# A change to a kernel

A Trainium2 kernel in raw Bass. Each change is traced through the code before it is run; then its result is given, and at the end why.

## The inputs

From the reference program:

~~~python
D_MODEL = 1024
BATCH = 1
SEQ = 256
DEPTH = 2
PLE_DIM = 256
HEAD_DIM = 128
MIX_WIDTH = D_MODEL
N_HEADS_A = MIX_WIDTH // (2 * HEAD_DIM)
A_QK_DIM = HEAD_DIM // 2
A_V_DIM = HEAD_DIM
N_HEADS_B = MIX_WIDTH // (2 * HEAD_DIM)
N_HEADS_C = MIX_WIDTH // HEAD_DIM
ROPE_THETA = 500000.0
ROPE_FRACTION = 4
QBLK = 128
DILATED_PATTERNS = ((128, 1), (512, 4), (2048, 16))
FORGET_BIAS_INIT = 2.0
RMS_EPS = 1e-6
N_EVEN = (DEPTH + 1) // 2
N_ODD = DEPTH // 2
A_QK_WIDTH = N_HEADS_A * 2 * A_QK_DIM
A_V_WIDTH = N_HEADS_A * A_V_DIM
B_WIDTH = N_HEADS_B * HEAD_DIM
EVEN_IN = 2 * A_QK_WIDTH + A_V_WIDTH + 3 * B_WIDTH + N_HEADS_B + MIX_WIDTH
ODD_IN = 4 * MIX_WIDTH
GRID_W = 64
CTX_LEN = 256
HEAD_DIM_2 = 64
A_HEADS = (D_MODEL // HEAD_DIM_2) // 2
A_KV_HEADS = 2
A_WIDTH = A_HEADS * HEAD_DIM_2
B_HEADS = (D_MODEL // HEAD_DIM_2) // 2
B_WIDTH_2 = B_HEADS * HEAD_DIM_2
DECAY_LORA = 64
ICLR_LORA = 64
GATE_LORA = 128
C_HEADS = D_MODEL // HEAD_DIM_2
C_KV_HEADS = 4
def setup_inputs(seed=0):
    out = dict(first_inputs(seed))
    for name, value in second_inputs(seed + 1).items():
        if name != "x":
            out[name + "_2"] = value
    return out
def setup_inputs(seed=0):
    import zlib
    import numpy as np
    out = dict(_drawn_inputs(seed))
    spreads = {}
    factors = {'norm_g': 4.308,
     'b_forget': 64.0,
     'qn_a': 8.0,
     'kn_a': 8.0,
     'qn_b': 8.0,
     'kn_b': 8.0,
     'lam_q1': 8.0,
     'lam_q2': 2.767,
     'subln_g': 8.0,
     'qn_c': 8.0,
     'kn_c': 8.0,
     'b_mod_2': 11.476,
     'q_gain_2': 64.0,
     'k_gain_2': 64.0,
     'rwkv_w2_2': 5.659,
     'rwkv_a0_2': 3.381,
     'rwkv_a2_2': 2.744,
     'rwkv_k_k_2': 64.0,
     'rwkv_k_a_2': 59.576,
     'rwkv_gn_w_2': 64.0,
     'rwkv_gn_b_2': 64.0,
     'sink_2': 177.449,
     'ctx_2': 5.187,
     'c_ctx_2': 5.608,
     'ffn_in_2': 4.73,
     'ffn_out_2': 4.756,
     'rwkv_r_k_2': 8.0,
     'odd_w_in_2': 8.0,
     'odd_w_out_2': 8.0}
    for name, (base, spread) in spreads.items():
        noise = np.random.default_rng([zlib.crc32(name.encode()), seed]).standard_normal(out[name].shape)
        drawn = base * np.exp(spread * noise) if base else spread * noise
        out[name] = __import__('jax').numpy.asarray(drawn.astype(out[name].dtype))
    for name, factor in factors.items():
        out[name] = (out[name] * factor).astype(out[name].dtype)
    return out
~~~

## The kernel

This version passes the check below. Parts that the changes do not touch are left out, as marked.

~~~python
from contextlib import ExitStack
import numpy as np
import concourse.bass as bass
from concourse import mybir
ALU = mybir.AluOpType
ACT = mybir.ActivationFunctionType
F32 = mybir.dt.float32
F32R = mybir.dt.float32r
I32 = mybir.dt.int32
AX_X = mybir.AxisListType.X
P = 128
D = 1024
KC = D // P
SEQ = 256
CTX = 256
TOK = SEQ + CTX
COLS = 256
# ... lines 18 to 20 left out
SPLITS = 2
LAST_SPLITS = 5
EARLY = 3
OUT_FIRST = 4
WARM = 9
PAIR_LAG = 2
AHEAD = 3
D_FF = 2816
FFC = D_FF // P
# ... lines 30 to 39 left out
class Unit:
    def __init__(self, scores, parts, outs, dst, bufs, mask=None, mask_at=0, extra=0, minus=False):
        self.scores, self.parts, self.outs, self.dst, self.bufs = scores, parts, outs, dst, bufs
        self.mask, self.mask_at, self.minus = mask, mask_at, minus
        self.width = sum(width for _, _, width, _ in scores)
        self.keys = self.width - extra
# ... lines 46 to 134 left out
    at, out = 0, {}
# ... lines 136 to 139 left out
def schedule(s):
    for layer in range(2):
# ... lines 142 to 146 left out
    s["barrier"]()
    s["norm"]("split", (0, 0), TOK)
    s["ffn"](0, 0, TOK)
    s["barrier"]()
    s["norm"]("mixed", (0, 3), TOK)
    s["blend"](0)
    s["barrier"]()
    s["recurrence"]()
    s["barrier"]()
    s["project_parts"](TOK)
    s["barrier"]()
    s["norm"]("split", (0, 6), TOK)
    s["ffn"](0, 1, TOK)
    s["barrier"]()
    s["norm"]("split", (1, 0), TOK)
    s["ffn"](1, 0, TOK)
    s["barrier"]()
    s["norm"]("mixed", (1, 3), TOK)
# ... lines 165 to 171 stand in the diff
    s["norm"]("final", 0, SEQ)
    s["store"]()
# ... lines 174 to 179 left out
        self.slot, self.taken = 0, 0
# ... lines 181 to 193 left out
    halves = [("v", tile, m, j) for j, tile in enumerate(mixer["v"]) for m in range(2)]
# ... lines 195 to 200 left out
def mixer_order(layer):
    for h in range(32):
# ... lines 203 to 207 left out
        for what, later in (("rope", 12), ("stat", 10), ("root", 11), ("square", 9)):
# ... lines 209 to 211 left out
        if h in UNIT_AFTER[layer]:
            yield "unit", UNIT_AFTER[layer].index(h)
        if h == SILU_AFTER[layer]:
            yield "silu", 0
        yield "products", h
# ... lines 217 to 230 stand in the diff
        evicted = [0, 2, 3, 4, 5, 9, 10, 11, 12]
        places = (("rope", 3), ("stat", 1), ("root", 2), ("square", 0))
        pairs = [6 + n for n in range(12)] + [18, 19, 20]
    else:
        main = [("values", 0)] + [("half", n) for n in range(10)]
# ... lines 236 to 238 left out
    for at, item in enumerate(main + [("none", 0)]):
# ... lines 240 to 245 left out
        for what, later in places:
            for i, begun in enumerate(evicted):
                if begun + later == at:
                    yield what, i
# ... lines 250 to 255 stand in the diff
def weight_order():
    order = []
# ... lines 258 to 285 left out
    names = "start norm barrier recurrence store".split()
# ... lines 287 to 291 left out
def ffn_halves(order, n):
    halves = []
    for at, (name, which, j) in enumerate(order):
# ... lines 295 to 297 left out
        elif name == "ffn_out" and which == n:
            part, j = j
            halves += [Half("out", at, m, *FF_OUT_PARTS[part], 2 * j + m) for m in range(2)]
    return halves
def blend_halves(order, layer):
    halves = []
    for name, j in BLENDS[layer]:
        at = order.index((name, 0, j))
# ... lines 306 to 309 left out
        elif name == "w_in_r":
            halves += [Half("shift", at, m, 0, KC, 2 * j + m) for m in range(2) if 2 * j + m < 15]
# ... lines 312 to 319 stand in the diff
        self.n = 0
    def next(self):
        self.n += 1
        return (self.n - 1) % BANKS, (self.n - 1) // BANKS
# ... lines 324 to 327 left out
        before = self.seen.get(name, 0)
        self.seen[name] = before + more
        return before
def build(nc, ins, out):
    order = weight_order()
    with ExitStack() as ctx:
# ... lines 334 to 336 left out
        def sem(name):
            if name not in sems:
                sems[name] = ctx.enter_context(nc.semaphore(name))
            return sems[name]
        psum = [ctx.enter_context(nc.psum_tensor(f"bank{b}", [P, 512], F32)) for b in range(BANKS)]
# ... lines 342 to 347 left out
        w_hi = sb("w_hi", [P, SPLITS, KC, P], F32R)
        w_lo = sb("w_lo", [P, SPLITS, KC, P], F32R)
# ... lines 350 to 365 left out
        lam = sb("lam", [P, 8])
# ... lines 367 to 371 left out
        def param(name, k=0, n=1):
            a, _ = par_at[name]
            return par[:, a + k:a + k + n]
# ... lines 375 to 381 left out
        parts_of_x, parts_of_w = ([P, KC, TOK], F32R), ([P, SPLITS, KC, P], F32R)
# ... lines 383 to 391 left out
        with ExitStack() as stack:
            common = phase("mix", {"const": f(two_n), "small": f(s2_n), "o": f(KC, TOK)}, stack)
            ph3 = phase("rec", {"r": f(4, TOK), "k": f(4, TOK), "v": f(4, TOK), "lora": f(3, TOK), "temps": f(8, TOK),
                                "own": f(4, 2 * TOK), "more": f(8, TOK), "bt1": f(4, TOK),
                                "vt": f(4, 512), "total": f(2, 2, 4, 4)})
            ph2 = phase("mix_in", {"before": f(15, TOK), "x_hi": parts_of_x, "x_lo": parts_of_x, "w_hi": parts_of_w, "w_lo": parts_of_w,
                                   "q": f(4, TOK), "k": f(1, TOK), "v": f(4, P), "pT": f(2, 512)})
            ph2["p"] = hn[:, 0:6, :]
            mixed = [ph2]
            for ph in (ph2, ph3):
                ph.update(common)
# ... lines 403 to 416 stand in the diff
                return [ph5[name][:, chunks, :].rearrange("p c (k m) -> p (c k) m", m=P) for name in ("h_hi", "h_lo")]
            return w_hi[:, n % SPLITS], w_lo[:, n % SPLITS]
        def last_half(n):
            s = n % LAST_SPLITS
# ... lines 421 to 426 stand in the diff
            return ring[h.tile % RING][:].rearrange("p (c k m) -> p c k m", k=2, m=COLS)[:, 0:h.nk // 2, :, h.m * P:(h.m + 1) * P]
        y_sum = hn[:, 4:8, :]
# ... lines 429 to 437 left out
        def s2(name):
            return pick(ph2["small"], s2_at, name)
        def c4(name):
            return pick(ph4["const"], win_at, name)
        def mixer_steps(layer):
            def pair(tensor, c, *how):
                return Step(tensor[:, c:c + 2, :].rearrange("p c t -> p (c t)"), SEQ, *how)
            steps = []
# ... lines 446 to 475 left out
        half_cols = [slice(0, SEQ), slice(SEQ, TOK)]
# ... lines 477 to 522 left out
        def units_of(kind):
# ... lines 524 to 556 left out
            elif kind == "gqa":
                for j in range(4):
                    for t in range(2):
                        cols = slice(t * P, (t + 1) * P)
                        for half in range(2):
                            rows = slice(64 * half, 64 * half + 64)
                            sc = [(ph2["q"][rows, j, cols], ph2["k"][rows, 0, k0:k0 + SEQ], SEQ, []) for k0 in (0, SEQ)]
                            pv = [(kt, ph2["v"][:, kt, rows]) for kt in range(4)]
                            us.append(Unit(sc, 1, [(64 * half, 64, pv)], ph2["o"][:, j, cols].unsqueeze(1), bufs=ph2))
            elif kind == "gqa_ctx":
                for g in range(2):
                    for t in range(2):
                        cols = slice(SEQ + t * P, SEQ + (t + 1) * P)
                        for half in range(2):
                            rows = slice(64 * half, 64 * half + 64)
                            sc, outs = [], []
# ... lines 573 to 576 left out
            else:
                for j in range(8):
                    for t in range(2):
                        cols = slice(t * P, (t + 1) * P)
                        for half in range(2):
                            rows = slice(64 * half, 64 * half + 64)
                            kv = 2 * (j // 4) + half
                            head = 4 * kv + j % 4
# ... lines 585 to 591 stand in the diff
        def wkv_pairs(direction):
            return [2, 3, 0, 1] if direction == 0 else [3, 2, 1, 0]
# ... lines 594 to 628 left out
        def decays(hf):
            sums = [[("sums", d, hf, n) for n in range(5 + d)] for d in range(2)]
            products = [[("decay", d, hf, n) for n in range(6)] for d in range(2)]
            return sums, products
        def readout(hf):
# ... lines 634 to 636 left out
            for g in range(2):
                yield ("normed", hf, g)
                yield ("affine", hf, g)
            for g in range(2):
# ... lines 641 to 647 stand in the diff
            out, before = list(readout(1)), len(late)
            for k, step in enumerate(wkv_order()):
                if step != ("state", 3, 1):
                    yield ("scan", *step)
# ... lines 652 to 660 left out
        def by_head(h):
            return slice(h * C, (h + 1) * C)
# ... lines 663 to 702 left out
        def _(pe):
# ... lines 704 to 711 left out
            def take_bank():
                b, use = turns.next()
                if use:
                    pe.wait_ge(bank_free[b], use)
                return psum[b], bank_full[b]
            done_tiles, last_product = [0], [0]
            def take_tile():
                n = tile_no[0]
                tile_no[0] += 1
                if done_tiles[0]:
                    b, use = last_product[0] % BANKS, last_product[0] // BANKS
                    pe.wait_ge(bank_full[b], use + 1)
                    pe.nop().then_inc(sem("tile_used"), done_tiles[0])
                    done_tiles[0] = 0
                pe.wait_ge(slot_loaded[n % RING], 16 * (n // RING + 1))
                return ring[n % RING]
            def release_tile(product=None):
                done_tiles[0] += 1
                last_product[0] = turns.n - 1 if product is None else product
# ... lines 731 to 734 left out
            def start():
                pe.wait_ge(sem("lam_products"), 1)
                bank, full = take_bank()
                pe.matmul(bank[:, 0:2], ones[0:64, :], lam[0:64, 0:2], start=True, stop=True).then_inc(full, 1)
# ... lines 739 to 749 left out
            sums, sums_base = [], [0]
# ... lines 751 to 763 left out
            def wait_normed(kc):
                pe.wait_ge(sem("normed"), tally.seen.get("normed", 0) - KC + kc + 1)
            def norm_and_count(kind, which, tok, summed=None):
# ... lines 767 to 792 stand in the diff
                if c == 0:
                    out_base[:] = [tally("w_split", KC), tally("o_split", KC)]
                h = parts_out[c]
                pe.wait_ge(sem("w_split"), out_base[0] + c + 1)
# ... lines 797 to 800 left out
            def out_part(bank, c, kc, tok):
                high, low = mixed_half(0)(c)
                if c == 0:
                    pe.wait_ge(sem("o_split"), out_base[1] + kc + 1)
                hi, lo = ph2["x_hi"][:, kc, 0:tok], ph2["x_lo"][:, kc, 0:tok]
# ... lines 806 to 809 left out
                if kc == 0 and c > 0:
                    mm.then_inc(sem("w_used"), 1)
                return pe.matmul(bank[:, 0:tok], low[:, kc, :], hi, start=False, stop=kc == KC - 1)
            out_base = []
            def project_parts(tok):
                for c, h in enumerate(parts_out):
# ... lines 816 to 822 left out
                    for kc in range(OUT_FIRST if c == 0 else 0, KC):
                        if c == KC - 1 and kc == KC - 2:
                            sum_squares(KC - 2, tok)
# ... lines 826 to 840 stand in the diff
                steps = blend_steps(layer)
                norms, scores = head_norms(steps), attention_pairs(units)
                b_r = tally("heads_roped", sum(st.rope is not None for st in steps))
# ... lines 844 to 847 left out
                def k_and_values():
                    (bank, full), (v_bank, v_full) = take_bank(), take_bank()
                    keep_busy(bank)
                    pe.wait_ge(sem("w_split"), b_w + 1)
                    tile_no[0] = halves[0].tile + 1
                    w = ring[halves[0].tile % RING]
                    high, low = mixed_half(layer)(0)
                    held["v"] = (turns.n - 1) % BANKS, (turns.n - 1) // BANKS
                    for kc in range(KC):
                        wait_normed(kc)
                        hi, lo = mixed[layer]["x_hi"][:, kc, :], mixed[layer]["x_lo"][:, kc, :]
# ... lines 859 to 870 left out
                def dense(n):
                    h = halves[n]
                    pe.wait_ge(sem("w_split"), b_w + n + 1)
# ... lines 874 to 887 left out
                            mm.then_inc(sem("w_used"), 1)
# ... lines 889 to 1144 left out
                            pe.wait_ge(sem("w_split"), b_w + n + 1)
# ... lines 1146 to 1154 left out
                            mm.then_inc(sem("w_used"), 1)
# ... lines 1156 to 1161 left out
                    pe.wait_ge(sem("w_split"), b_w + n + 1)
# ... lines 1163 to 1194 left out
                            mm.then_inc(sem("w_used"), 1)
# ... lines 1196 to 1414 left out
            schedule(dict(
                start=start, norm=norm_and_count, blend=blend, project=project, project_parts=project_parts, mixer=mixer, leave=leave,
                barrier=barrier, ffn=ffn, recurrence=recurrence, store=store))
        @block.scalar
        def _(act):
            turns, tally = Turns(), Tally()
# ... lines 1421 to 1426 left out
            def full_bank():
                b, use = turns.next()
                act.wait_ge(bank_full[b], use + 1)
                return psum[b], bank_free[b]
            def wait_read(free):
                act.wait_ge(free, (turns.n - 1) // BANKS + 1)
            def start():
# ... lines 1434 to 1437 left out
                bank, free = full_bank()
                nc.scalar.activation(lam[:, 2:4], bank[:, 0:2], ACT.Exp).then_inc(free, 1)
# ... lines 1440 to 1451 stand in the diff
            out_used = [0]
            def out_high(kc, tok):
                nc.scalar.activation(ph2["x_hi"][:, kc, 0:tok], ph2["o"][:, kc, 0:tok], ACT.Copy).then_inc(sem("o_hi_ready"), 1)
# ... lines 1455 to 1459 left out
            def project_parts(tok):
# ... lines 1461 to 1478 left out
                        act.wait_ge(bank_free[b], use + 1)
                        square(c - 1, tok)
# ... lines 1481 to 1497 stand in the diff
                    link(nc.scalar.activation(step_of[d][hf][:, m, :], rate[d][hf][:, m, :], ACT.Identity,
                                              scale=param("k_a", m), bias=less[:, m:m + 1]))
            def exps(d, hf):
# ... lines 1501 to 1506 left out
            def blend(layer):
                halves, units = parts_of[layer], blend_units(layer)
                used = tally("w_used", len(halves) - 1)
                norms, scores = head_norms(blend_steps(layer)), attention_pairs(units)
                def dense(n):
                    h = halves[n]
                    if h.kind == "shift":
# ... lines 1514 to 1516 left out
                        nc.scalar.activation(rec_chunks[h.c], bank[:, :], ACT.Copy, scale=keep[:, h.c:h.c + 1]).then_inc(sem("kept"), 1)
# ... lines 1518 to 1522 left out
                    else:
                        nc.scalar.activation(ph2[h.kind][:, h.c, :], bank[:, :], ACT.Copy).then_inc(free, 1)
                        wait_read(free)
                def values():
                    for half in range(2 if layer else 1):
                        bank, free = full_bank()
                        v = ph4["v"][:, 2 * half:2 * half + 2, :] if layer else ph2["v"][:, :, :]
                        nc.scalar.activation(v.rearrange("p t c -> p (t c)"), bank[:, :], ACT.Copy).then_inc(free, 1)
# ... lines 1531 to 1534 left out
                def lora():
# ... lines 1536 to 1538 left out
                    nc.scalar.activation(ph3["lora"][:, 0, :], ph3["lora"][:, 0, :], ACT.Tanh).then_inc(sem("lora_ready"), 1)
                    nc.scalar.activation(ph3["lora"][:, 2, :], ph3["lora"][:, 2, :], ACT.Sigmoid)
                def feature(what, *how):
# ... lines 1542 to 1549 left out
                    elif what == "exps":
                        exps(*how)
                shifted = {}
# ... lines 1553 to 1558 stand in the diff
                        values()
                    elif what == "pair":
# ... lines 1561 to 1567 left out
            def barrier():
# ... lines 1569 to 1572 left out
            def exp_and_ln():
                if table[0] != "natural_log_exp_and_others":
                    table[0] = "natural_log_exp_and_others"
                    act.preload_act_table_set(table[0])
            def other_table():
                table[0] = None
            roots, sums = [0], []
            def root_of_sums(r, tok):
                b, use = sums[-1]
                act.wait_ge(bank_full[b], use + 1)
                nc.scalar.activation(r, psum[b][:, 0:tok], ACT.Ln, scale=1.0 / D, bias=param("eps")).then_inc(sem("sums_read"), 1)
                act.wait_ge(sem("sums_read"), len(sums))
# ... lines 1585 to 1590 left out
            def square(c, tok):
                if c >= 4:
                    act.wait_ge(sem("square_taken"), taken[0] + c - 3)
                nc.scalar.activation(squares[c % 4][:, 0:tok], x[:, c, 0:tok], ACT.Square).then_inc(sem("squares"), 1)
# ... lines 1595 to 1605 stand in the diff
                act.wait_ge(slot_loaded[h.tile % RING], 16 * (h.tile // RING + 1))
                if n >= LAST_SPLITS:
                    act.wait_ge(sem("w_used"), used + n - LAST_SPLITS + 1)
                nc.scalar.activation(last_half(n)[0][:, 0:h.nk // 2], raw_last(h), ACT.Copy).then_inc(sem("w_hi_ready"), 1)
            def norm_stage(kind, which, tok, summed):
# ... lines 1611 to 1627 left out
                if kind in ("split", "mixed"):
                    layer, v = which
                    b = tally("x_scaled", KC)
                    for kc in range(KC):
# ... lines 1632 to 1639 left out
                        nc.scalar.activation(x_hi[:, kc, 0:tok], hn[:, kc, 0:tok], ACT.Copy).then_inc(sem("x_hi_ready"), 1)
# ... lines 1641 to 1656 left out
            def attention(us):
# ... lines 1658 to 1660 left out
                def step(i):
                    if i < n:
                        b, use = turns.next()
                    if 2 <= i < n + 2:
                        u = us[i - 2]
                        bank, free = full_bank()
                        nc.scalar.activation(u.bufs["pT"][:, (i - 2) % 2, 0:u.width], bank[:, 0:u.width], ACT.Copy).then_inc(sem("pT_ready"), 1)
                        act.wait_ge(sem("pT_ready"), b_t + i - 1)
                        act.nop().then_inc(free, 1)
                    if i < n:
# ... lines 1671 to 1673 left out
                        for k in range(u.parts):
                            last = nc.scalar.activation(u.bufs["p"][:, i % 3, k * w:(k + 1) * w], psum[b][:, k * w:(k + 1) * w], ACT.Exp,
                                                        bias=stats[:, i % 4, k:k + 1],
                                                        accum_out=stats[:, i % 4, 2 + k:3 + k])
                        last.then_inc(bank_free[b], 1)
                        act.wait_ge(bank_free[b], use + 1)
                        act.nop().then_inc(sem("exp_ready"), 1)
                    if i >= 3:
# ... lines 1682 to 1686 left out
                        nc.scalar.activation(u.dst, bank[p0:p0 + dv, 0:k * P].rearrange("p (k t) -> p k t", k=k),
                                             ACT.Copy).then_inc(free, 1)
                return step, came_out
            def attention_pairs(us):
                n = len(us) // 2
                b_max = tally("pair_max", 2 * n)
                lag, slots = PAIR_LAG, 2 * PAIR_LAG + 2
                def step(i):
                    taken = [turns.next() for _ in range(2)] if i < n else []
                    if i >= lag + 1:
# ... lines 1697 to 1703 stand in the diff
                            bank, free = full_bank()
                            nc.scalar.activation(u.bufs["pT"][:, e, 0:u.keys], bank[:, 0:u.keys], ACT.Copy).then_inc(free, 1)
                    for e, (b, _) in enumerate(taken):
                        u, at = us[2 * i + e], (2 * i + e) % 4
                        act.wait_ge(sem("pair_max"), b_max + 2 * i + e + 1)
                        w = u.width // u.parts
                        for k in range(u.parts):
                            last = nc.scalar.activation(u.bufs["p"][:, (2 * i + e) % slots, k * w:(k + 1) * w],
                                                        psum[b][:, k * w:(k + 1) * w], ACT.Exp, bias=stats[:, at, k:k + 1],
                                                        accum_out=stats[:, at, 2 + k:3 + k])
                        last.then_inc(bank_free[b], 1)
                return step
            def mixer(layer):
# ... lines 1717 to 1724 left out
                def dense(h):
# ... lines 1726 to 1728 left out
                    if kind == "v":
                        nc.scalar.activation(ph1["v"][:, m, c * COLS:(c + 1) * COLS], bank[:, 0:COLS], ACT.Copy).then_inc(free, 1)
                    elif kind == "heads":
                        nc.scalar.activation(ph1["q"][:, c, :], bank[:, 0:SEQ], ACT.Copy).then_inc(free, 1)
                    elif h <= SILU_AFTER[layer]:
                        nc.scalar.activation(ph1["z"][:, c, :], bank[:, 0:SEQ], ACT.Copy).then_inc(free, 1)
# ... lines 1735 to 1952 left out
        def _(dve):
# ... lines 1954 to 1960 left out
            def full_bank():
                b, use = turns.next()
                dve.wait_ge(bank_full[b], use + 1)
                return psum[b], bank_free[b]
            def wait_read(free):
                dve.wait_ge(free, (turns.n - 1) // BANKS + 1)
            def modulate(t, parts=range(4), products=ms2):
                layer, j = t // MOD_TILES, t % MOD_TILES
                for part in parts:
                    if part % 2 == 0:
                        dve.wait_ge(sem(f"mod_rows_in{part // 2}"), 16 * (t + 1))
                    if t in (0, MOD_AFTER_SCAN) and part == 0:
                        dve.wait_ge(sem("c_silu_ready"), 2 if t else 1)
                    dst = modv[:, layer].rearrange("p v k c -> p (v k) c")[:, 2 * j + part // 2, part % 2:part % 2 + 1]
                    link(V.scalar_tensor_tensor(products[:].rearrange("p a b -> p (a b)"), mod_rows[:, part // 2, :], 1.0,
                                                c_silu[:, part % 2, :], ALU.mult, ALU.mult, accum_out=dst))
                    if part % 2:
                        dve.nop().then_inc(sem("mod_rows_used"), 1)
                    if part == 3 and j % 4 == 3:
                        complete(layer, j // 4)
            def complete(layer, v):
                done = modv[:, layer, v]
                link(V.tensor_tensor(done, done, param("b_mod", 72 * layer + KC * v, KC).unsqueeze(2).broadcast_to([P, KC, 2]), ALU.add))
                if v in (1, 4, 7):
                    link(V.tensor_scalar(done, done, 1.0, None, ALU.add))
                if v in (2, 8):
                    link(V.tensor_scalar(done, done, 0.5, None, ALU.mult))
            def beside():
# ... lines 1989 to 1996 stand in the diff
                link(V.tensor_scalar(lam[:, 5:6], lam[:, 4:5], -LAM_INIT, None, ALU.add))
                for k, (name, by) in enumerate((("qn_a", 64 ** -0.5), ("qn_b", 128 ** -0.5), ("qn_c", 128 ** -0.5),
                                                ("q_gain", 64 ** -0.5), ("subln", 1.0 - LAM_INIT))):
                    link(V.tensor_scalar(gains[:, k:k + 1], param(name), by, None, ALU.mult))
# ... lines 2001 to 2003 left out
            def mean(v, tok, scale, eps_value):
                bank, free = full_bank()
                link(V.tensor_scalar(v, bank[:, 0:tok], scale, eps_value, ALU.mult, ALU.add))
                dve.nop().then_inc(free, 1)
                dve.nop().then_inc(sem("mean_ready"), 1)
            def mean_of_sums(v, tok):
                b, use = sums[-1]
                dve.wait_ge(bank_full[b], use + 1)
                dve.wait_ge(sem("sums_read"), len(sums))
                link(V.tensor_scalar(v, psum[b][:, 0:tok], 1.0 / D, EPS, ALU.mult, ALU.add))
                dve.nop().then_inc(bank_free[b], 1)
# ... lines 2015 to 2020 left out
            sums = []
            split_base = [0]
            def split_low(halves, n, place=split_half):
                h = halves[n]
                if n == 0:
                    split_base[0] = tally("w_hi_ready", len(halves))
                dve.wait_ge(sem("w_hi_ready"), split_base[0] + n + 1)
                high, low = place(n)
                V.tensor_tensor(low[:, 0:h.nk, :], raw_half(h), high[:, 0:h.nk, :].bitcast(F32),
                                ALU.subtract).then_inc(sem("w_split"), 1)
            def split_low_last(halves, n):
# ... lines 2032 to 2035 left out
                high, low = last_half(n)
                V.tensor_tensor(low[:, 0:h.nk // 2], raw_last(h), high[:, 0:h.nk // 2].bitcast(F32),
                                ALU.subtract).then_inc(sem("w_split"), 1)
            def norm(kind, which, tok, summed=None):
# ... lines 2040 to 2045 stand in the diff
                if kind == "split":
                    halves = halves_of[2 * which[0] + (which[1] > 0)]
                    split = split_low_last if which == (1, 6) else split_low
                b_hi = tally("x_hi_ready", KC) if kind in ("split", "mixed") else 0
                def low_part(kc):
                    dve.wait_ge(sem("x_hi_ready"), b_hi + kc + 1)
                    to = ph5 if kind == "split" else mixed[which[0]]
                    V.tensor_tensor(to["x_lo"][:, kc, 0:tok], hn[:, kc, 0:tok], to["x_hi"][:, kc, 0:tok].bitcast(F32),
                                    ALU.subtract).then_inc(sem("normed"), 1)
# ... lines 2055 to 2072 left out
            def shift(c):
# ... lines 2074 to 2078 left out
                link(V.scalar_tensor_tensor(d3[:, :, 1:SEQ], b3[:, :, 0:SEQ - 1], param("mu", c),
                                            d3[:, :, 1:SEQ], ALU.mult, ALU.add))
# ... lines 2081 to 2087 stand in the diff
                    gated_add(bank, free, layer, 5, c, tok)
            def out_low(kc, tok):
                dve.wait_ge(sem("o_hi_ready"), kc + 1)
                V.tensor_tensor(ph2["x_lo"][:, kc, 0:tok], ph2["o"][:, kc, 0:tok], ph2["x_hi"][:, kc, 0:tok].bitcast(F32),
                                ALU.subtract).then_inc(sem("o_split"), 1)
# ... lines 2093 to 2096 left out
            def project_parts(tok):
# ... lines 2098 to 2100 left out
                for c in range(KC):
                    if 2 <= c + 1 < KC:
                        split_low(parts_out, c + 1, mixed_half(0))
                    if c == 4:
                        sums.append(turns.next())
                    bank, free = full_bank()
                    gated_add(bank, free, 0, 5, c, tok)
# ... lines 2108 to 2114 stand in the diff
                    dve.nop().then_inc(sem("logs0"), 1)
                elif n == 4:
                    total = ph3["total"][:, 1, hf].rearrange("p m c -> p (m c)")
                    link(V.tensor_copy(total, inc1_chunks[:, :, C - 1]))
                    link(V.tensor_tensor(exc1_chunks, total.unsqueeze(2).broadcast_to([P, 16, C]), inc1_chunks, ALU.subtract))
                else:
                    link(V.tensor_tensor(inc, exc, sig[1][hf], ALU.add))
                    dve.nop().then_inc(sem("logs1"), 1)
            def decay(d, hf, n):
                cols = half_cols[hf]
# ... lines 2125 to 2140 left out
                else:
                    link(V.tensor_tensor(bt, bt, a, ALU.mult))
                    dve.nop().then_inc(sem(f"decayed{d}"), 1)
            def bonus_in(hf):
                cols = half_cols[hf]
                for m in range(4):
                    last = V.scalar_tensor_tensor(bonus_of[hf][:, m, :], ph3["r"][:, m, cols], param("r_k", m), ph3["k"][:, m, cols],
                                                  ALU.mult, ALU.mult)
                link(last)
# ... lines 2150 to 2156 stand in the diff
                    decay(*how)
                elif what == "bonus_in":
                    bonus_in(*how)
            def blend(layer):
                halves, units = parts_of[layer], blend_units(layer)
                norms, scores = head_norms(blend_steps(layer)), attention_pairs(units)
                if layer == 0:
                    link(V.tensor_tensor(keep[:], param("mu", 0, 15), param("mu", 15, 15), ALU.add))
                    link(V.tensor_scalar(keep[:], keep[:], -1.0, 1.0, ALU.mult, ALU.add))
# ... lines 2166 to 2172 stand in the diff
                            shift(halves[i].c)
                        else:
# ... lines 2175 to 2186 left out
            def gated_add(bank, free, layer, v, c, tok):
                parts = [(0, slice(0, SEQ)), (1, slice(SEQ, TOK))][:tok // SEQ]
                for k, cols in parts:
                    last = V.scalar_tensor_tensor(x[:, c, cols], bank[:, cols], modv[:, layer, v, c, k:k + 1],
                                                  x[:, c, cols], ALU.mult, ALU.add)
                last.then_inc(free, 1)
            def barrier():
# ... lines 2194 to 2196 left out
            def head_norms(steps):
                def chunks(st, t):
                    return t.rearrange("p (c t) -> p c t", t=st.tok)
                def step(what, i):
# ... lines 2201 to 2203 left out
                    elif what == "root":
                        done = sem("qk_normed" if st.rope else "heads_plain")
# ... lines 2206 to 2256 left out
            def attention_pairs(us):
                n = len(us) // 2
                lag, read, slots = PAIR_LAG, {}, 2 * PAIR_LAG + 2
                def largest(i):
                    read[i] = []
                    for e in range(2):
# ... lines 2263 to 2265 left out
                        src = bank[:, 0:u.width].rearrange("p (k w) -> p k w", k=u.parts)
                        if u.mask is not None:
                            part = src[:, :, u.mask_at:u.mask_at + u.mask.shape[2]]
                            link(V.tensor_tensor(part, part, u.mask, ALU.add))
                        V.tensor_reduce(stats[:, (2 * i + e) % 4, 0:u.parts], src, AX_X, ALU.max, negate=True).then_inc(sem("pair_max"), 1)
                def rescaled(i):
# ... lines 2272 to 2276 left out
                    for e in range(2):
                        for k in range(u.parts):
                            pk = u.bufs["p"][:, (2 * i + e) % slots, k * w:(k + 1) * w]
                            last = V.tensor_scalar(pk, pk, stats[:, at + e, 4 + k:5 + k], None, ALU.mult)
                    last.then_inc(sem("pair_ready"), 1)
                def step(i):
                    if i < n:
                        largest(i)
# ... lines 2285 to 2291 stand in the diff
                return step
            def mixer(layer):
# ... lines 2294 to 2308 left out
                def rope_tables():
                    magic = 1.5 * 2 ** 23
                    two_pi = 2 * np.pi
                    hi = float(np.float32(6.28125))
# ... lines 2313 to 2568 left out
    part = w[k0 * P:(k0 + nk) * P, j * COLS:(j + 1) * COLS]
# ... lines 2570 to 2573 left out
def _by_head(order, width=64):
# ... lines 2575 to 2589 left out
    order = weight_order()
# ... lines 2591 to 2650 left out
~~~

## The check

Each version is built for the chip and then run in the instruction-level simulator with its race detector on. The run must end, and the outputs must be finite and agree with the reference within bounds. A version can fail by a data race, a semaphore race, a deadlock, NaN or inf, wrong values, a read of memory that it has not written, or a refusal by the build. The simulator fills memory that was never written with NaN and refuses most reads of bytes that still belong to an earlier tile.

## Change 1, to the kernel above

~~~diff
--- before.py
+++ after.py
@@ -165,7 +165,6 @@
     s["blend"](1)
     s["barrier"]()
     s["project"]("w_out_2o", 1, SEQ)
-    s["barrier"]()
     s["norm"]("split", (1, 6), SEQ)
     s["ffn"](1, 1, SEQ)
     s["barrier"]()
@@ -217,14 +216,16 @@
 BLENDS = ([("w_in_a", j) for j in (2, 0, 1)] + [("w_in_r", j) for j in (6, 7, 2, 3, 0, 1, 4, 5)],
           [("w_in_w", j) for j in (5, 4, 0, 1, 2, 3)])
 FEATURES_BEFORE = {
-    9: [("lora",)], 10: [*(("rates", "w2", d, 1, g) for d in range(2) for g in range(2)), ("exp_table",)],
-    11: [("sums", 0, 1, n) for n in range(2)], 12: [("sums", 0, 1, n) for n in range(2, 4)],
+    9: [("lora",)], 10: [("rates", "w2", 1, (0, 1)), ("exp_table",)],
+    11: [("rates", "w2", 1, (2, 3)), ("exp_table",), *(("sums", 0, 1, n) for n in range(2))], 12: [("sums", 0, 1, n) for n in range(2, 4)],
     13: [("sums", 0, 1, 4), ("sums", 1, 1, 0)], 14: [("sums", 1, 1, n) for n in range(1, 3)],
-    15: [*(("rates", "a2", d, 1, g) for d in range(2) for g in range(2)), ("exp_table",), *(("sums", 1, 1, n) for n in range(3, 5))],
-    16: [("steps", 0, 1), ("sums", 1, 1, 5)], 17: [("exps", 0, 1), ("steps", 1, 1)],
+    15: [("rates", "a2", 1, (0, 1)), ("exp_table",), *(("sums", 1, 1, n) for n in range(3, 5))],
+    16: [("rates", "a2", 1, (2, 3)), ("exp_table",), ("steps", 0, 1), ("sums", 1, 1, 5)], 17: [("exps", 0, 1), ("steps", 1, 1)],
     18: [("exps", 1, 1), *(("decay", 0, 1, n) for n in range(5))],
     19: [("decay", 0, 1, 5), ("bonus_in", 1), *(("decay", 1, 1, n) for n in range(2))],
     20: [("decay", 1, 1, n) for n in range(2, 6)]}
+OUT_SPLIT_AFTER = 8, 9
+OUT_SLOTS = 4
 def blend_order(layer):
     if layer == 0:
         main = [("half", 0), ("values", 0)] + [("half", n) for n in range(1, 20)]
@@ -250,6 +251,8 @@
         for i, place in enumerate(pairs):
             if place == at:
                 yield "pair", i
+                if layer and i in OUT_SPLIT_AFTER:
+                    yield "out_weight", OUT_SPLIT_AFTER.index(i)
 class Step:
     def __init__(self, flat, tok, gain, dim, scale, rope):
         self.flat, self.tok, self.gain, self.dim, self.scale, self.rope = flat, tok, gain, dim, scale, rope
@@ -312,8 +315,8 @@
         elif j < 5:
             halves += [Half("q", at, m, 0, KC, 2 * j + m) for m in range(2)]
     return halves
-def out_halves(order):
-    at = order.index(("w_out_2e", 0, 0))
+def out_halves(order, name):
+    at = order.index((name, 0, 0))
     return [Half("out", at + c // 2, c % 2, 0, KC, c) for c in range(KC)]
 class Turns:
     def __init__(self):
@@ -403,14 +406,16 @@
         win_at, win_n = columns({n: CONST_WIDTH[n] for n in CONST_GROUPS["win"]})
         ph4 = phase("win", {"const": f(win_n), "q": f(10, TOK), "v": f(4, 256), "o": f(KC, TOK),
                             "p": f(6, 400), "pT": f(2, 384),
-                            "x_hi": parts_of_x, "x_lo": parts_of_x, "w_hi": parts_of_w, "w_lo": parts_of_w})
+                            "x_hi": parts_of_x, "x_lo": parts_of_x,
+                            "w_hi": ([P, OUT_SLOTS, KC, P], F32R), "w_lo": ([P, OUT_SLOTS, KC, P], F32R)})
         mixed.append(ph4)
+        window_out = [ph4["o"][:, :, cols].bitcast(F32R) for cols in (slice(0, SEQ), slice(SEQ, TOK))]
         ph5 = phase("ffn", {n: ([P, k, TOK], F32R) for n, k in (("x_hi", KC), ("x_lo", KC), ("h_hi", FFC), ("h_lo", FFC))})
         ffn_gate, ffn_hidden = sq2, rs2
         squares = [sq2[:, 0, :], sq2[:, 1, :], rs2[:, 0, :], rs2[:, 1, :]]
         halves_of = [ffn_halves(order, n) for n in range(4)]
         parts_of = [blend_halves(order, layer) for layer in range(2)]
-        parts_out = out_halves(order)
+        parts_out, window_halves = out_halves(order, "w_out_2e"), out_halves(order, "w_out_2o")
         def split_half(n):
             if n < EARLY:
                 chunks = slice(FFC - 2 * (EARLY - n), FFC - 2 * (EARLY - n) + 2)
@@ -421,6 +426,9 @@
             return [ph5[name][:, 4 * s:4 * s + 4, SEQ:TOK].rearrange("p c (k m) -> p c k m", m=P) for name in ("h_hi", "h_lo")]
         def mixed_half(layer):
             return lambda n: (mixed[layer]["w_hi"][:, n % SPLITS], mixed[layer]["w_lo"][:, n % SPLITS])
+        def window_half(n):
+            slot = (n + SPLITS) % OUT_SLOTS
+            return ph4["w_hi"][:, slot], ph4["w_lo"][:, slot]
         def raw_half(h):
             return ring[h.tile % RING][:].rearrange("p (k c) -> p k c", k=KC)[:, 0:h.nk, h.m * P:(h.m + 1) * P]
         def raw_last(h):
@@ -585,7 +593,7 @@
                             sc = [(ph4["q"][rows, j, cols], ph4["q"][rows, 8 + j // 4, k0:k0 + 192], 192, []) for k0 in (P, P + 192)]
                             sc.append((c4("sink_q")[0:4, cols], param("sink_k", 2 * head, 2)[0:4, :], 2, []))
                             pv = [(kt, ph4["v"][:, 1 + kt, 64 * kv:64 * kv + 64]) for kt in range(3)]
-                            us.append(Unit(sc, 1, [(64 * half, 64, pv)], ph4["o"][:, j, cols].unsqueeze(1), bufs=ph4,
+                            us.append(Unit(sc, 1, [(64 * half, 64, pv)], [part[:, j, cols].unsqueeze(1) for part in window_out], bufs=ph4,
                                            mask=mask_of(c4("window"), t, 1, P, SEQ), extra=2))
             return us
         SRC["o2w"] = ph4["o"]
@@ -641,7 +649,7 @@
                 yield ("gate", hf, g)
         def recurrence_order():
             sums, products = decays(0)
-            rates = [("rates", w, d, 0, g) for w in ("w2", "a2") for d in range(2) for g in range(2)]
+            rates = [("rates", w, 0, (m,)) for w in ("w2", "a2") for m in range(4)]
             late = [("vt", 2), ("vt", 3), ("bonus", 1), ("vt", 0), ("vt", 1), *rates, ("bonus_in", 0), *sums[0], ("bonus", 0),
                     *sums[1][0:2], ("steps", 0, 0), ("exps", 0, 0), *sums[1][2:], *products[0][0:2], ("steps", 1, 0), ("exps", 1, 0),
                     *products[0][2:], *products[1]]
@@ -767,26 +775,29 @@
                 norm(kind, which, tok, kind != "gain" if summed is None else summed)
                 tally("normed", KC)
             def project(name, layer, tok):
-                o = ph4["o"] if layer else ph2["o"]
-                for c in range(KC):
-                    m = c % 2
-                    if m == 0:
-                        w = take_tile()
+                b_w = tally("w_split", KC)
+                for c, h in enumerate(window_halves):
+                    pe.wait_ge(sem("w_split"), b_w + c + 1)
+                    tile_no[0] = h.tile + 1
+                    if h.m == 1:
+                        release_tile()
                     bank, full = take_bank()
-                    product = turns.n - 1
-                    if m == 1 and c > 1:
+                    high, low = window_half(c)
+                    if h.m == 1 and c > 1:
                         sum_squares(c - 3, tok)
                         sum_squares(c - 2, tok)
                     for kc in range(KC):
                         if c == KC - 1 and kc == KC - 2:
                             sum_squares(KC - 2, tok)
-                        mm = pe.matmul(bank[:, 0:tok], w[:, kc * COLS + m * P:kc * COLS + (m + 1) * P],
-                                       o[:, kc, 0:tok], start=kc == 0, stop=kc == KC - 1)
+                        hi, lo = (part[:, kc, :] for part in window_out)
+                        mm = pe.matmul(bank[:, 0:tok], high[:, kc, :], hi, start=kc == 0, stop=False)
                         if kc == 0:
                             first(mm)
+                        mm = pe.matmul(bank[:, 0:tok], high[:, kc, :], lo, start=False, stop=False)
+                        if kc == 0 and c > 0:
+                            mm.then_inc(sem("w_used"), 1)
+                        mm = pe.matmul(bank[:, 0:tok], low[:, kc, :], hi, start=False, stop=kc == KC - 1)
                     mm.then_inc(full, 1)
-                    if m == 1:
-                        release_tile(product)
                 sum_squares(KC - 1, tok)
             begun_out = []
             def begin_out(c):
@@ -826,15 +837,16 @@
                         mm = out_part(bank, c, kc, tok)
                     mm.then_inc(full, 1)
                 sum_squares(KC - 1, tok)
-            def rates(w, d, hf, g):
-                rows = by_head(d)
-                bank, full = take_bank()
+            def rates(w, hf, ms):
+                taken = [take_bank() for d in range(2)]
                 pe.wait_ge(sem("lora_ready"), 1)
-                for k in range(2):
-                    m = 2 * g + k
-                    mm = pe.matmul(bank[:, k * SEQ:(k + 1) * SEQ], s2(w)[rows, m * P:(m + 1) * P],
-                                   ph3["lora"][rows, int(w == "a2"), half_cols[hf]], start=True, stop=True)
-                mm.then_inc(full, 1)
+                for k, m in enumerate(ms):
+                    for d, (bank, full) in enumerate(taken):
+                        rows = by_head(d)
+                        mm = pe.matmul(bank[:, k * SEQ:(k + 1) * SEQ], s2(w)[rows, m * P:(m + 1) * P],
+                                       ph3["lora"][rows, int(w == "a2"), half_cols[hf]], start=True, stop=True)
+                        if m == ms[-1]:
+                            mm.then_inc(full, 1)
             def blend(layer):
                 halves, units = parts_of[layer], blend_units(layer)
                 b_w = tally("w_split", len(halves))
@@ -1440,12 +1452,19 @@
                 other_table()
                 act.wait_ge(sem("c_in"), 16)
                 nc.scalar.activation(c_silu[:], c_silu[:], ACT.Silu).then_inc(sem("c_silu_ready"), 1)
+            window_used = [0]
+            def window_weight(n):
+                if n == 0:
+                    window_used[0] = tally("w_used", KC - 1)
+                split_high(window_halves, n, window_used[0], window_half, 0, OUT_SLOTS)
             def project(name, layer, tok):
+                window_weight(2)
+                window_weight(3)
                 for c in range(KC):
+                    if 4 <= c + 3 < KC:
+                        window_weight(c + 3)
                     if c == 4:
                         sums.append(turns.next())
-                    if c == KC - 2:
-                        exp_and_ln()
                     b, use = turns.next()
                     act.wait_ge(bank_free[b], use + 1)
                     square(c, tok)
@@ -1481,17 +1500,17 @@
                 b, use = came[KC - 1]
                 act.wait_ge(bank_free[b], use + 1)
                 square(KC - 1, tok)
-            def rates(w, d, hf, g):
+            def rates(w, hf, ms):
                 other_table()
-                bank, free = full_bank()
                 to, bias = (sig, "w0") if w == "w2" else (rate, "a0")
-                for k in range(2):
-                    m = 2 * g + k
-                    last = nc.scalar.activation(to[d][hf][:, m, :], bank[:, k * SEQ:(k + 1) * SEQ], ACT.Sigmoid, bias=param(bias, 4 * d + m))
-                last.then_inc(free, 1)
-                wait_read(free)
-                if w == "w2":
-                    act.nop().then_inc(sem("sigmoids"), 2)
+                for d in range(2):
+                    bank, free = full_bank()
+                    for k, m in enumerate(ms):
+                        last = nc.scalar.activation(to[d][hf][:, m, :], bank[:, k * SEQ:(k + 1) * SEQ], ACT.Sigmoid, bias=param(bias, 4 * d + m))
+                    last.then_inc(free, 1)
+                    wait_read(free)
+                    if w == "w2":
+                        act.nop().then_inc(sem(f"sigmoids{d}"), len(ms))
             def steps_of(d, hf):
                 act.wait_ge(sem(f"logs{d}"), 2 - hf)
                 for m in range(4):
@@ -1553,6 +1572,8 @@
                 for what, i in blend_order(layer):
                     if what == "half":
                         dense(i)
+                    elif what == "out_weight":
+                        window_weight(i)
                     elif what == "next":
                         split_high(halves, i, used, mixed_half(layer), 0)
                     elif what == "values":
@@ -1595,11 +1616,11 @@
                 if c == KC - 1:
                     taken[0] += 4
             taken = [0]
-            def split_high(halves, n, used, place=split_half, private=EARLY):
+            def split_high(halves, n, used, place=split_half, private=EARLY, slots=SPLITS):
                 h = halves[n]
                 act.wait_ge(slot_loaded[h.tile % RING], 16 * (h.tile // RING + 1))
-                if n >= SPLITS + private:
-                    act.wait_ge(sem("w_used"), used + n - SPLITS + 1)
+                if n >= slots + private:
+                    act.wait_ge(sem("w_used"), used + n - slots + 1)
                 nc.scalar.activation(place(n)[0][:, 0:h.nk, :], raw_half(h), ACT.Copy).then_inc(sem("w_hi_ready"), 1)
             def split_high_last(halves, n, used):
                 h = halves[n]
@@ -1697,7 +1718,10 @@
                         u = us[2 * (i - lag - 1)]
                         bank, free = full_bank()
                         k = len(u.outs)
-                        nc.scalar.activation(u.dst, bank[:, 0:k * P].rearrange("p (k t) -> p k t", k=k), ACT.Copy).then_inc(free, 1)
+                        src, dst, done = bank[:, 0:k * P].rearrange("p (k t) -> p k t", k=k), u.dst, free
+                        if u.bufs is ph4:
+                            dst, done = u.dst[0], sem("high_out")
+                        nc.scalar.activation(dst, src, ACT.Copy).then_inc(done, 1)
                     if lag <= i < n + lag:
                         for e in range(2):
                             u = us[2 * (i - lag) + e]
@@ -1989,8 +2013,6 @@
                 if (t := side.take()) is not None:
                     modulate(t)
             def start():
-                lv = param("lam", 0, 4).rearrange("p (a b) -> p a b", b=2)
-                V.tensor_tensor(lam[:, 0:2], lv[:, :, 0], lv[:, :, 1], ALU.mult).then_inc(sem("lam_products"), 1)
                 b, use = turns.next()
                 dve.wait_ge(bank_free[b], use + 1)
                 link(V.tensor_tensor(lam[:, 4:5], lam[:, 3:4], lam[:, 2:3], ALU.subtract))
@@ -2040,6 +2062,8 @@
                 summed = kind != "gain" if summed is None else summed
                 if not summed:
                     dve.wait_ge(sem("params_in"), 16)
+                    lv = param("lam", 0, 4).rearrange("p (a b) -> p a b", b=2)
+                    V.tensor_tensor(lam[:, 0:2], lv[:, :, 0], lv[:, :, 1], ALU.mult).then_inc(sem("lam_products"), 1)
                     sums.append(turns.next())
                 mean_of_sums(ms2[:, 0, 0:tok], tok)
                 refine(rstd[:, 0:tok], ms2[:, 0, 0:tok])
@@ -2081,7 +2105,11 @@
                 V.scalar_tensor_tensor(d3[:, :, 0:SEQ - 1], b3[:, :, 1:SEQ], param("mu", 15 + c),
                                        d3[:, :, 0:SEQ - 1], ALU.mult, ALU.add).then_inc(free, 1)
             def project(name, layer, tok):
+                split_low(window_halves, 2, window_half)
+                split_low(window_halves, 3, window_half)
                 for c in range(KC):
+                    if 4 <= c + 3 < KC:
+                        split_low(window_halves, c + 3, window_half)
                     if c == 4:
                         sums.append(turns.next())
                     bank, free = full_bank()
@@ -2108,7 +2136,7 @@
             def summed_logs(d, hf, n):
                 inc, exc = (homes[0]["rt"][hf], homes[0]["kt"][hf]) if d == 0 else (inc1, exc1)
                 if n < 4:
-                    dve.wait_ge(sem("sigmoids"), 8 * (1 - hf) + 4 * d + n + 1)
+                    dve.wait_ge(sem(f"sigmoids{d}"), 4 * (1 - hf) + n + 1)
                     link(V.tensor_tensor_scan(inc[:, n, :], c2("reset")[:, 0:SEQ], sig[d][hf][:, n, :], 0.0, ALU.mult, ALU.add))
                 elif d == 0:
                     link(V.tensor_tensor(exc, inc, sig[0][hf], ALU.subtract))
@@ -2150,7 +2178,8 @@
                 dve.nop().then_inc(sem("bonus_in"), 1)
             def feature(what, *how):
                 if what == "rates":
-                    turns.next()
+                    for d in range(2):
+                        turns.next()
                 elif what == "sums":
                     summed_logs(*how)
                 elif what == "decay":
@@ -2166,7 +2195,9 @@
                     link(V.tensor_scalar(less[:], param("k_a", 0, 4), -1.0, 1.0, ALU.mult, ALU.add))
                     dve.nop().then_inc(sem("keep_ready"), 1)
                 for what, i in blend_order(layer):
-                    if what == "next":
+                    if what == "out_weight":
+                        split_low(window_halves, i, window_half)
+                    elif what == "next":
                         split_low(halves, i, mixed_half(layer))
                     elif what == "half":
                         if halves[i].kind == "shift":
@@ -2285,7 +2316,14 @@
                     if 1 <= i < n + 1:
                         rescaled(i - 1)
                     if i >= lag + 1:
-                        turns.next()
+                        u = us[2 * (i - lag - 1)]
+                        if u.bufs is ph4:
+                            bank, free = full_bank()
+                            dve.wait_ge(sem("high_out"), i - lag)
+                            src = bank[:, 0:P].unsqueeze(1)
+                            V.tensor_tensor(u.dst[1], src, u.dst[0].bitcast(F32), ALU.subtract).then_inc(free, 1)
+                        else:
+                            turns.next()
                     if lag <= i < n + lag:
                         for e in range(2):
                             turns.next()
~~~

### Trace

1. Hunks in order.
- Schedule: the barrier after `project` is removed.
- `FEATURES_BEFORE`: rates are regrouped by `ms`.
- `blend_order`: yields `out_weight` after pairs 8 and 9.
- `out_halves` takes a name.
- ph4: `w_hi`/`w_lo` get 4 slots; `window_out` views ph4 `o`.
- New `window_half`; window units carry two destinations.
- Recurrence rates become 8 items with one chunk each.
- PE: `project` uses three products per chunk; `rates` takes two banks.
- ACT: `window_weight`, `project`, `rates`, the `slots` argument, and the `high_out` increment.
- DVE: lam product moved to `norm`; splits in `project`; `sigmoids{d}`; a second turn per rates; low output part.

2. Lam product. The DVE write moves under `if not summed`, after `params_in` reaches 16. PE `start` waits for `lam_products` 1. Could `start` precede that norm, so that DVE waits in `start` for a bank whose product needs the later increment? The old `start` opened by reading `param("lam")` with no wait of its own, whereas this norm holds the `params_in` wait. That fits norm before start, though the schedule lines and the DVE preamble are left out. No printed line places start first. A second unsummed norm would rewrite equal values after DVE had already waited on the first use. No failure is shown.

3. Rates, bank turns. PE takes two banks, ACT calls `full_bank()` for each d, and DVE does two `turns.next()`. For `ms=(0,1)`: m=0 writes columns 0:256 of banks A and B, m=1 writes 256:512, and each full increments on its m=1 product. ACT reads the same k columns. For `(m,)`, k=0 only, columns 0:256. Every product has start and stop, so cleared bits lose no partial sum. Row groups 0:64 and 64:128 go to different banks, so they keep to the Trainium skill's PSUM page, by which different row tiles are not able to access the same bank at the same time. This closes.

4. Sigmoid counts. hf=1: `(0,1)` adds 2 to sigmoids0 and sigmoids1, `(2,3)` brings both to 4. DVE waits n+1 = 1..4. hf=0: four single chunks give 5..8, and DVE waits 4+n+1 = 5..8. Each nop follows `wait_read(free)`, so the activation has completed. The a2 second group at 16 comes before `("steps", 0, 1)` in the same list, so all four rate chunks exist. `exp_table` follows each group. The homes of `sig` and `rate` are left out; only later writes are made there. Counts agree.

5. Window output. At step i=3, lag=2, ACT writes `u.dst[0]` and raises `high_out` to 1; DVE waits `i - lag` = 1. Middle i=10 waits 8. Last, n=16, i=18: waits 16 and ACT has made 16 increments. ACT no longer increments the bank's free; DVE's subtract does so once. Could both read the bank together and collide? DVE waits for completion of the ACT read, so no. Shapes: `[P,1,128]` on all three operands; only one DVE input is PSUM. Both outputs are F32R views of ph4 `o`: columns 0:256 high, 256:512 low. The turn stays between `largest` and the pT turns on DVE, as on ACT. ACT's output step precedes DVE's need and depends on earlier exps and rescales, so no cycle is seen.

6. Early weight slots. `window_half`: n=0→slot 2, 1→3, 2→0, 3→1, 4→2, 7→1. Blend splits use slots 0 and 1, so n=0,1 do not touch them. n=2,3 are written after the post-blend barrier, when the blend products are done. Would `split_base[0]` be overwritten while blend halves remain? It requires every `next` before pair 8. The layer-1 `pairs` list is left out. Pair 8 scores j=4, late in a main of 11 items, and nothing printed puts a `next` after it.

7. Reuse. `split_high` for n=4 waits `used + 1`. PE's increment at c=1, kc=0 follows product 0, and the Trainium skill's tensor page says matmuls complete in order. So slot 2 is free. n=7 waits `used+4`, given at c=4, after product 3, which used slot 1. The PE makes 7 increments, matching `tally("w_used", KC - 1)`. DVE's low half waits the high half, which waited the use.

8. Deadlock walk in `project`. ACT and DVE make n=2,3. At c=1 ACT's n=4 waits for PE c=1, which needs w_split 2, made in the blend. At c=3 ACT's n=6 needs PE c=3's first group, after `sum_squares(0)` and `(1)`; ACT issued squares 0 and 1 at c=0 and 1. At c=4 n=7 waits PE c=4, which needs n=4's split. The last, c=7, needs n=7, made at c=4. DVE's `gated_add(c)` follows split c+3, and PE c does not await that add. Sum bank: PE takes it after product 3, ACT and DVE before turn 4. These agree.

9. Ring release. `release_tile()` at m=1 comes after waiting w_split for both halves, so ACT and DVE have read the tile. The publishing line `first(mm)` is left out; it is called at every kc==0. No visible tile stays unreleased.

10. Removed barrier. Does the next norm write ph5 over ph4 while project reads it? ACT's last `square(7)` waits the free of product 7, which DVE gives after PE's full. So when ACT leaves project, every PE product and every DVE split is complete. DVE itself has waited full of product 7. The final sum reads `squares`, not ph4, and `sums` full follows it before the root. Other engines' norm and barrier bodies are left out. The dropped `exp_and_ln()` was redundant in effect: an earlier `exp_and_ln()` has already set that table, the blend's Exp keeps it, and project uses only Square and Copy.

11. Space. The two buffers grow 8192 B each, 16384 B in ph4. ph4 without `const` is 119168 B; ph5 is 122880 B. The const width and fixed buffers are left out, so the total cannot be formed.

12. Numerics: high·hi + high·lo + low·hi, one start at kc=0 and one stop at kc=7, omits only low·low. Values remain accurate.

13. Weighing. The riskiest new access is ph5 writing over ph4 with no barrier, closed by `act.wait_ge(bank_free[b], use + 1)` before the last square. Residual risks are the hidden place of pair 8, the space total and the start order. The forecast is a pass.

Verdict before the run: it passes the check (chance of passing: 73 in 100).

### Result

The version passed the check.

## Why change 1 passed

A near version failed with a data race:

~~~text
RaceCondition: Single-core race (core 0)
READ(win_o) without proper synchronization with prior op WRITE(win_o) which is DVE instruction #1875, but this READ is only synchronized with DVE instructions through #1874.
Prior Instruction I-24978 : DVE TensorTensor wait:S[high_out]>=14 out=[dt.float32r@win_o_set+3456:[[4096, 128], [1, 128]]] in=[dt.float32@bank7_set:[[512, 128], [1, 128]], dt.float32@win_o_set+3200:[[4096, 128], [1, 128]]] op=AluOpType.subtract  update:S[bank_free7]++1
[cut]
~~~

From that version to this one:

~~~diff
--- before.py
+++ after.py
@@ -164,6 +164,6 @@
     s["norm"]("mixed", (1, 3), TOK)
     s["blend"](1)
+    s["barrier"]()
     s["project"]("w_out_2o", 1, SEQ)
-    s["barrier"]()
     s["norm"]("split", (1, 6), SEQ)
     s["ffn"](1, 1, SEQ)
~~~

The place that could most easily have broken is the new output half. For each of the 16 output pairs DVE writes the low part into `win_o` with `V.tensor_tensor(u.dst[1], src, u.dst[0].bitcast(F32), ALU.subtract).then_inc(free, 1)`. PE then reads it in `project` as `lo`. Its only signal is the bank's free count. `project` first waits for `w_split` counts whose splits DVE issued in the blend after pairs 8 and 9, before the last low parts, and waits for a bank's free count only when it takes that bank again. No printed wait in `project` is for the output itself. The `s["barrier"]()` between `s["blend"](1)` and `s["project"]("w_out_2o", 1, SEQ)` orders all those writes before the first read.

The near version had that barrier after `project`. Its message names DVE #1875, `wait:S[high_out]>=14`, writing at +3456. With 512 columns per chunk this is chunk 6, columns 384 to 511, the low part of pair index 13. Its update is `S[bank_free7]++1`. The read was ordered only through #1874. The message does not print the reader; it is likely the PE product of chunk 6 with `lo`.

The rule, from the message and the code: a read on another engine than the write needs a wait or barrier that covers the write's completion. Neither version was run on a chip.

The trace in hindsight. One clause of step 4 is false: "only later writes are made there" holds for the places of hf=1, but in `recurrence_order` the old list did both d=0 groups before the d=1 groups, while each new item writes both directions, so the d=1 chunks m=0 to 2 of hf=0 are written at earlier items (chunk m=0 at item 0 of its weight instead of item 2). The pass shows that this did no harm. The forecast rested mainly on steps 5, 7, 8 and 10. Step 5 ordered ACT's read, DVE's read and the bank's reuse, but did not ask what orders DVE's low write before PE's read in `project`. Step 6 used the "post-blend barrier" for weight slots 0 and 1 only, and step 13 named the ph5 overlay as the riskiest access, so the real risk was left unclosed although the line was in sight. Steps 2, 4, 6, 9, 10 and 11 leaned on left-out lines: the order of start, the homes of `sig`, the places of the pairs, `first(mm)`, the norm bodies and the constant widths. The pass settles those doubts for the build and the simulator.

To carry over. When a barrier is removed or moved around a stage that reads a buffer another engine has just begun to write, list each write whose only signal is a bank's free count, and name the wait or barrier that puts it before the reader.
